# A change to a kernel

A Trainium2 kernel in raw Bass. Each change is traced through the code before it is run; then its result is given, and at the end why.

## The inputs

From the reference program:

~~~python
D_MODEL = 1024
BATCH = 1
SEQ = 512
DEPTH = 1
CHUNK = 64
Q_BLOCK = 128
N_MEM = 256
HEAD_DIM = 64
A_HEADS = 4
A_QK_DIM = HEAD_DIM
A_V_DIM = 2 * HEAD_DIM
B_HEADS = 8
B_DIM = HEAD_DIM
B_LEFT_CHUNKS = 8
B_BAND = B_LEFT_CHUNKS + 1
REL_CLIP = 128
C_HEADS = 4
C_DIM = 128
D_FF = 2816
ROPE_THETA = 10000.0
EPS = 1e-6
NEG = -1e30
N_BRANCH = 3
A_Q = A_HEADS * 2 * A_QK_DIM
A_V = A_HEADS * A_V_DIM
B_W = B_HEADS * B_DIM
C_W = C_HEADS * C_DIM
BRANCH_W = 512
IN_COLS = 2 * A_Q + A_V + 3 * B_W + C_W
_first_inputs = first_inputs
_narrow_inputs = first_inputs
MEM_LEN = 256
NSA_HEADS = 16
NSA_KV_GROUPS = 4
NSA_HPG = NSA_HEADS // NSA_KV_GROUPS
CMP_LEN = 32
CMP_STRIDE = 16
CMP_HIDDEN = 256
SEL_BLOCK = 64
SEL_TOPK = 8
WINDOW = 512
ROPE_THETA_2 = 500000.0
ROPE_DIM = HEAD_DIM // 4
RNN_WIDTH = D_MODEL
RNN_BLOCKS = 16
RNN_BLOCK_DIM = RNN_WIDTH // RNN_BLOCKS
CONV_WIDTH = 4
RGLRU_C = 8.0
XATTN_HEADS = 4
XATTN_WIDTH = XATTN_HEADS * HEAD_DIM
D_FF_2 = 4 * D_MODEL
def setup_inputs(seed=0):
    out = dict(first_inputs(seed))
    for name, value in second_inputs(seed + 1).items():
        if name != "x":
            out[name + "_2"] = value
    return out
def setup_inputs(seed=0):
    import zlib
    import numpy as np
    out = dict(_drawn_inputs(seed))
    spreads = {}
    factors = {'mem_2': 8.0,
     'g_mix_2': 8.0,
     'w_in_2': 8.0,
     'cmp_pos_k_2': 8.0,
     'cmp_pos_v_2': 64.0,
     'w_cmp_k1_2': 8.0,
     'w_cmp_k2_2': 8.0,
     'w_cmp_v1_2': 8.0,
     'w_cmp_v2_2': 8.0,
     'conv_w_2': 64.0,
     'conv_b_2': 64.0,
     'w_rg_a_2': 64.0,
     'b_rg_a_2': 64.0,
     'w_rg_i_2': 64.0,
     'b_rg_i_2': 64.0,
     'rg_lambda_2': 64.0,
     'g_mem_2': 8.0,
     'w_mem_kv_2': 8.0,
     'w_xo_2': 8.0,
     'w_o_2': 8.0,
     'g_mlp_2': 64.0,
     'g_final_2': 8.062,
     'w_up_2': 6.456,
     'w_down_2': 5.896}
    for name, (base, spread) in spreads.items():
        noise = np.random.default_rng([zlib.crc32(name.encode()), seed]).standard_normal(out[name].shape)
        drawn = base * np.exp(spread * noise) if base else spread * noise
        out[name] = __import__('jax').numpy.asarray(drawn.astype(out[name].dtype))
    for name, factor in factors.items():
        out[name] = (out[name] * factor).astype(out[name].dtype)
    return out
~~~

## The kernel

This version passes the check below. Parts that the changes do not touch are left out, as marked.

~~~python
import math
from contextlib import ExitStack
import numpy as np
import concourse.bass as bass
from concourse import mybir
F32 = mybir.dt.float32
F32R = mybir.dt.float32r
ACT = mybir.ActivationFunctionType
ALU = mybir.AluOpType
AX = mybir.AxisListType
P = 128
T = 512
TT = T // P
D = 1024
DC = D // P
MEM = 256
MT = MEM // P
# ... lines 18 to 26 left out
VEC_COLS = {}
# ... lines 28 to 37 left out
NVEC = _at
# ... lines 39 to 47 left out
NCST = _at
# ... lines 49 to 52 left out
        at, n = CST_COLS[name]
# ... lines 54 to 56 left out
    chunk, causal = np.zeros((P, T), f), np.zeros((P, T), f)
# ... lines 58 to 81 left out
def build(nc, a, out):
    ctx = ExitStack()
    with ctx:
        sem = lambda name: ctx.enter_context(nc.semaphore(name))
# ... lines 86 to 99 left out
        cst = place("cst", [P, NCST])
# ... lines 101 to 103 left out
        xT = place("xT", [P, DC, T])
        hH = place("hH", [P, DC, T], F32R)
        hL = place("hL", [P, DC, T], F32R)
# ... lines 107 to 111 left out
        mv = place("mv", [P, MT, 512])
        m2kT = place("m2kT", [P, 2, MEM])
        m2v = place("m2v", [P, MT, 256])
        norm_at = top[0]
        sqb = [place(f"sqb{s}", [P, T]) for s in range(2)]
        acc = place("acc", [P, T])
        htmp = [place(f"htmp{s}", [P, T]) for s in range(2)]
        diag = place("diag", [P, TT, P])
# ... lines 120 to 122 left out
        vec = place("vec", [P, NVEC])
        st = place("st", [P, 96])
        nst = place("nst", [P, 3, TT, 8])
        eps = place("eps", [P, 1])
        gs = place("gs", [P, 8])
        lamw = place("lamw", [P, 8])
# ... lines 129 to 136 left out
        bias = place("bias", [P, T], at=S_at + 8192)
# ... lines 138 to 142 left out
        def V(name, c=0, n=1):
            at, _ = VEC_COLS[name]
            return vec[:, at + c:at + c + n]
# ... lines 146 to 151 stand in the diff
        tkM = place("tkM", [P, MT, 512])
        xin = place("xin", [P, TT, D], at=top[0])
# ... lines 154 to 157 left out
        act_t = [place(f"act_t{s}", [P, T]) for s in range(2)]
# ... lines 159 to 225 left out
        yx = place("yx", [P, DC, T])
        y2H = place("y2H", [P, DC, T], F32R, at=arena + 40960)
# ... lines 228 to 234 stand in the diff
        w_lo = [sem(f"w_lo{s}") for s in range(2)]
        slot0_used = sem("slot0_used")
        mm_full = [sem(f"mm_full{b}") for b in range(8)]
        mm_free = [sem(f"mm_free{b}") for b in range(8)]
        pool_cst = sem("pool_cst")
        dve_step, act_step = sem("dve_step"), sem("act_step")
        sq_ready, sq_used = sem("sq_ready"), sem("sq_used")
        stat_full, sd_ready, diag_ready, rr_full = sem("stat_full"), sem("sd_ready"), sem("diag_ready"), sem("rr_full")
        h_tmp, h_hi, h_lo = sem("h_tmp"), sem("h_hi"), sem("h_lo")
        g_hi, g_lo, g_prod = sem("g_hi"), sem("g_lo"), sem("g_prod")
        tok_sq, tok_red, tok_sd, tok_ready = sem("tok_sq"), sem("tok_red"), sem("tok_sd"), sem("tok_ready")
        turn_full, turn_free = sem("turn_full"), sem("turn_free")
        def rows(w):
            return w.rearrange("(c p) n -> p c n", p=P)
        def cols_of(w, base, step, n=256):
            return lambda i: rows(w)[:, :, bass.ds(i * step + base, n)]
        stages = {}
        count = {"k": 0, "b": [0] * 8, "s0": 0}
        def stage(name, its, src, shp, banks, rel):
            stages[name] = dict(its=its, src=src, shp=shp, k0=count["k"], m0=list(count["b"]), rel=rel,
                                s0=count["s0"], name=name)
            count["k"] += its
            for b in banks:
# ... lines 258 to 267 stand in the diff
            src = [lambda i, s=s: rows(w)[:, r0:r0 + nk, bass.ds(i * 256 + 128 * s, 128)] for s in range(2)]
            stage(name, its, src, [(nk, 128)] * 2, (0, 2), [0, 2])
        def ffn_stages(n, wg, wu, wd):
            for half, (c0, its, nk) in enumerate(((0, 6, 12), (1536, 5, 10))):
# ... lines 272 to 280 stand in the diff
        for n in range(3):
            wb = a["w_branch"][0, n]
            stage(f"gate{n}", 4, [cols_of(a["w_gate"][0], 1024 * n, 256), cols_of(wb, 0, 256)],
# ... lines 284 to 298 left out
        for half in range(2):
# ... lines 300 to 309 left out
        def chunk(t, c):
            return t[:, c, :]
        def f32(ap):
            return ap.bitcast(F32)
        NORMS = ("ffn1", "mix", "ffn2", "final", "g_mix", "g_mlp", "g_final")
        NORM = {n: j for j, n in enumerate(NORMS)}
        HSET = {n: j for j, n in enumerate(("ffn1", "mix", "y1", "ffn2", "g_mix", "y2", "g_mlp"))}
        GAIN = {"ffn1": "ffn1_norm", "mix": "mix_norm", "ffn2": "ffn2_norm", "final": "final_norm",
                "g_mix": "g_mix", "g_mlp": "g_mlp", "g_final": "g_final"}
        G0, at = {}, 0
# ... lines 320 to 323 left out
        for n, tiles, chunks in (("mk", MT, 4), ("m2", 0, 2), ("aq", 4, 4), ("ak", 4, 4), ("oa", 0, 4), ("bq", 4, 4),
                                 ("bk", 4, 4), ("cq", 4, 4), ("q0", 4, 4), ("q1", 4, 4), ("kk", 4, 4)):
# ... lines 326 to 328 left out
        red0, at = {}, 0
# ... lines 330 to 337 left out
        xt_ready, x_turned, mem_norm_ready, mem_lo, mem_turned, mem_hi, mem_sd, mem_sq = (sem(x) for x in (
# ... lines 339 to 346 left out
        silu_done, gate_done, merge_done = sem("silu_done"), sem("gate_done"), sem("merge_done")
# ... lines 348 to 350 left out
        for n, its, steps, turns, maps, groups in (("A", 2, 16, 8, 2, 2), ("B", 4, 8, 8, 4, 1), ("C", 2, 8, 8, 2, 2),
                                                   ("N0", 2, 36, 36, 18, 2), ("N1", 2, 36, 36, 18, 2),
                                                   ("X", 2, 8, 8, 4, 1)):
            attn_at[n] = dict(its=its, n=steps, S0=atc[0], T0=atc[1], M0=atc[2], O0=atc[3], turns=turns, maps=maps, groups=groups)
            atc = [atc[0] + its * steps, atc[1] + its * turns, atc[2] + its * maps, atc[3] + its * groups]
        s_full, s_taken, s_masked, s_exp, s_norm = (sem(x) for x in ("s_full", "s_taken", "s_masked", "s_exp", "s_norm"))
        t_full, t_free, pv_done, o_free = (sem(x) for x in ("t_full", "t_free", "pv_done", "o_free"))
        bias_ready, pair_ready = sem("bias_ready"), sem("pair_ready")
        oa_sq, oa_sd, oa_ready = (sem(x) for x in ("oa_sq", "oa_sd", "oa_ready"))
        S_RING, T_RING, PV_RING, O_RING = 4, 2, 3, 2
        def load_tile(sp, S, i, s):
            nk, nc_ = S["shp"][s]
            dst = wraw[s][:, 0:nk * nc_].rearrange("p (c n) -> p c n", c=nk)
            sp.dma_start(dst, S["src"][s](i)).then_inc(w_raw[s], 16)
# ... lines 365 to 383 stand in the diff
                sp.wait_ge(out_copied, DC)
                sp.dma_start(out[0, tt * P:(tt + 1) * P, :], xin[:, tt, :]).then_inc(sp_out, 16)
            sp.wait_ge(sp_out, 16 * TT)
        def pool_squares(pool, j, first=False):
# ... lines 388 to 390 left out
            with pool.Fori(0, DC // 2) as i:
                for s in range(2):
                    pool.wait_ge(sq_ready, i * 2 + (8 * j + s + 1))
                    pool.wait_ge(sq_used, i * 2 + (8 * j + s + 2))
                    pool.tensor_tensor(acc[:, :], acc[:, :], sqb[s][:, :], ALU.add).then_inc(sq_used, 1)
        @block.gpsimd
        def _(pool):
            pool.memset(ones[:, :], 1.0).then_inc(pool_cst, 1)
            pool.memset(eps[:, :], EPS).then_inc(pool_cst, 1)
            pool.memset(kcT[:, :, :], 0.0).then_inc(pool_cst, 1)
            pool.memset(vcp[:, :, :], 0.0).then_inc(pool_cst, 1)
# ... lines 402 to 407 stand in the diff
                    if h < 6:
                        pool.wait_ge(o_free, O_RING + attn_at["B"]["O0"])
# ... lines 410 to 418 left out
            pool.wait_ge(sq_ready, 8 * NORM["final"] + 1)
            for m, a_ in enumerate((acc, acc_g)):
                pool.memset(a_[:, :], 0.0).then_inc(acc_zero, 1)
                pool.wait_ge(acc_zero, NORM["final"] + 1 + m)
            with pool.Fori(0, DC) as i:
                for s, a_ in enumerate((acc, acc_g)):
# ... lines 425 to 431 stand in the diff
                pool.dma_start(w2c[:, m, :, :], a[f"w_cmp_{n}2_2"][0].rearrange("(c p) n -> p c n", p=P)).then_inc(cmp_in, 16)
# ... lines 433 to 476 left out
        def full(S, b, i):
            return i + (S["m0"][b] + 1)
        def free_before(S, b, i):
            return i + (S["m0"][b] + 1)
        def free_after(S, b, i):
            return i + (S["m0"][b] + 2)
# ... lines 483 to 491 left out
        def dve_split(dve, S, s, i):
            if S["name"] == LAST and isinstance(i, int) and i == S["its"] - 1:
                return
            dve.wait_ge(w_hi[s], i + (S["k0"] + 2))
            dve.tensor_tensor(wlo[s][:, :], wraw[s][:, :], f32(whi[s][:, :]), ALU.subtract).then_inc(w_lo[s], 1)
# ... lines 497 to 639 left out
        def dve_attention(dve, order, names, mask_of, gate_of=None):
# ... lines 641 to 694 left out
        def mm3(pe, o, lh, ll, rh, rl, start, stop):
            pe.matmul(o, lh, rh, start=start, stop=False)
            pe.matmul(o, lh, rl, start=False, stop=False)
            return pe.matmul(o, ll, rh, start=False, stop=stop)
        def pe_cols(pe, S, banks, rh, rl, ready, n=T, fresh=False, between={}):
# ... lines 700 to 728 left out
            if fresh:
# ... lines 730 to 733 left out
                else:
                    with pe.Fori(1, S["its"]) as i:
                        body(i)
# ... lines 737 to 757 stand in the diff
                        if ("chunk", k) in between:
                            between["chunk", k]()
                if s == 0 and not outside:
                    mm.then_inc(slot0_used, 1)
# ... lines 762 to 765 left out
        def pe_sums(pe, name):
            j = NORM[name]
            pe.wait_ge(sq_used, 2 + 8 * (j + 1))
            pe_stat(pe, j, acc, 4)
        def pe_spread(pe, n, bank):
            pe.wait_ge(diag_ready, n)
            pe.matmul(ps[bank][:, :], ones[:, :], diag[:, :, :].rearrange("p a b -> p (a b)"), start=True, stop=True).then_inc(rr_full, 1)
        def pe_norm(pe, name):
            pe_sums(pe, name)
            pe_spread(pe, NORM[name] + 1, 5)
        def pe_sums_pair(pe):
            j = NORM["g_mix"]
            pe.wait_ge(sq_used, 2 + 8 * (j + 1))
            for m, a_ in enumerate((acc, acc_g)):
                pe_stat(pe, j, a_, 4 + 3 * m)
# ... lines 781 to 787 stand in the diff
                pe.wait_ge(tok_ready, t0 + tiles)
            for c in range(nchunks):
                if c0 + c >= 4:
                    pe.wait_ge(turn_free, c0 + c - 3)
                for t in range(tiles):
                    mm = pe.transpose(ps[4 + (c0 + c) % 4][:, t * P:(t + 1) * P], cols(t, c), ident)
                mm.then_inc(turn_full, 1)
# ... lines 795 to 805 left out
        def no_wait(pe, s, kc):
# ... lines 807 to 812 left out
        mem_cols = lambda t, c: tkM[:, t, c * P:(c + 1) * P]
        tk_cols = lambda t, c: tk[:, t, c * P:(c + 1) * P]
        k2_cols = lambda t, c: tk2[:, t, c * P:(c + 1) * P]
        def pe_ffn(pe, n, name, between={}):
            for half in range(2):
                pe_cols(pe, stages[f"up{n}{half}"], QUAD, hh, hl, hset_ready(name), fresh=half == 0,
                        between=between if half == 0 else {})
                pe_cols(pe, stages[f"dn{n}{half}"], [(0,), (2,)], gh, gl, gready(f"{n}{half}"))
# ... lines 821 to 827 left out
        def pv_pair(ob, qt, nk, val, src, start=True, stop=True):
# ... lines 829 to 876 left out
        def pe_rg(pe):
            pe.wait_ge(rg_in, 64)
            for c in range(DC):
# ... lines 880 to 882 left out
                for m in range(2):
# ... lines 884 to 921 stand in the diff
            pe_toks(pe, stages["ak"], 0, hH, hL, no_wait)
            pe_turn(pe, "aq", tk_cols, 4)
            pe_toks(pe, stages["av"], 0, hH, hL, no_wait)
# ... lines 925 to 928 left out
            pe_toks(pe, stages["bq"], 0, hH, hL, no_wait)
# ... lines 930 to 1004 left out
            for s in range(2):
                pe.wait_ge(w_lo[s], S["k0"] + 1)
                for g in range(4):
# ... lines 1008 to 1013 left out
                    mm.then_inc(mm_full[b], 1)
            pe_cols(pe, stages["m2g"], QUAD, hh, hl, no_wait)
            pe_cols(pe, stages["wo2"], QUAD, lambda i, s, kc: y2H[:, kc, :], lambda i, s, kc: y2L[:, kc, :],
                    hset_ready("y2"), fresh=True)
            for half in range(2):
                pe_cols(pe, stages[f"mu{half}"], QUAD, hh, hl, hset_ready("g_mlp"), fresh=half == 0,
                        between={} if half else {("chunk", 3): lambda: pe_sums(pe, "g_mlp"),
                                                 ("chunk", 7): lambda: pe_spread(pe, NORM["g_mlp"] + 1, 5)})
# ... lines 1022 to 1028 stand in the diff
                    mm = pe.transpose(ps[6 + c % 2][:, t * P:(t + 1) * P], htmp[c % 2][:, t * P:(t + 1) * P], ident)
                mm.then_inc(out_turned, 1)
        def act_norm_scale(act, name):
# ... lines 1032 to 1046 stand in the diff
            return vec[:, bass.ds(c + VEC_COLS[GAIN[name]][0], 1)]
        def act_hi(act, name, c):
            act.activation(hH[:, c, :], xT[:, c, :], ACT.Copy, scale=gain_of(name, c)).then_inc(h_hi, 1)
        def act_sq(act, j, c, i=0):
            act.wait_ge(sq_used, i * 2 + (8 * j + c + 1))
            act.activation(sqb[c % 2][:, :], xT[:, i * 2 + c, :], ACT.Square).then_inc(sq_ready, 1)
        def act_ffn_up(act, n, half):
            S = stages[f"up{n}{half}"]
# ... lines 1055 to 1067 stand in the diff
                    act.activation(gH[:, i * 2 + g, :], prod[g][:, :], ACT.Copy).then_inc(g_hi, 1)
                act_split(act, S, 1, i)
            loop(act, S["its"], body)
        def act_down(act, key, j=None, nxt=None):
# ... lines 1072 to 1092 left out
        def act_quad(act, name, evac, after=None):
            S = stages[name]
            def body(i):
                for b in range(4):
                    act.wait_ge(mm_full[b], full(S, b, i))
# ... lines 1098 to 1102 left out
            loop(act, S["its"], body)
        def act_tok_norm(act, name, tiles, heads, tkb):
# ... lines 1105 to 1120 stand in the diff
                act.wait_ge(tok_red, r0 + t + 1)
                act.activation(nst[:, 1, t, 0:heads], nst[:, 0, t, 0:heads],
                               ACT.Sqrt, bias=eps[:, 0:1], scale=heads / 512.0).then_inc(tok_sd, 1)
            if name == "cq":
                act_split(act, S, 1, 0)
        def act_turned(act, name, n, dst, scale=1.0, w=T):
            _, c0 = PREP[name]
            for c in range(n):
                act.wait_ge(turn_full, c0 + c + 1)
                act.activation(dst(c), ps[4 + (c0 + c) % 4][:, 0:w], ACT.Copy, scale=scale).then_inc(turn_free, 1)
        def act_plain_toks(act, name, i, dst, tiles=TT, src=lambda t: ps[t][:, :], r_at=None):
            S = stages[name]
            for t in range(tiles):
                r = {} if r_at is None else {"scale": st[:, r_at + t:r_at + t + 1]}
                act.wait_ge(mm_full[t], full(S, t, i))
                act.activation(dst(t), src(t), ACT.Copy, **r).then_inc(mm_free[t], 1)
            act_split(act, S, 1, i)
        @block.scalar
# ... lines 1139 to 1176 stand in the diff
            act.wait_ge(lam_sum, 1)
            act.activation(lamw[:, 2:4], lamw[:, 0:2], ACT.Exp).then_inc(lam_exp, 1)
            act_norm_scale(act, "mix")
# ... lines 1180 to 1348 left out
            for half in range(2):
                S = stages[f"mu{half}"]
                def body(i, S=S, half=half):
                    g0 = 16 * half
                    k0 = G0[f"m{half}"]
# ... lines 1354 to 1366 left out
        def dve_norm_scale(dve, order, name):
            j = NORM[name]
            dve.wait_ge(sd_ready, j + 1)
            order(dve.reciprocal(st[:, 4:8], st[:, 0:4]))
            dve.tensor_tensor(diag[:, :, :], ident.unsqueeze(1).broadcast_to([P, TT, P]),
                              st[:, 4:8].unsqueeze(2).broadcast_to([P, TT, P]), ALU.mult).then_inc(diag_ready, 1)
            dve.wait_ge(rr_full, j + 1)
        def dve_factor(dve, order, name):
            dve.wait_ge(sd_ready, NORM[name] + 1)
# ... lines 1376 to 1441 stand in the diff
            else:
                order.loop(S["its"], steps, body)
        def dve_quad(dve, name, work=None):
            S = stages[name]
            def body(i):
                for b in range(4):
                    if work:
                        work(i, b)
                    if b % 2 == 1:
                        dve_split(dve, S, b // 2, i)
            loop(dve, S["its"], body)
        def dve_tok_norm(dve, order, name, tiles, heads, tkb, rope=None):
# ... lines 1454 to 1459 stand in the diff
                dve.tensor_reduce(nst[:, 0, t, 0:heads], sqb[t % 2][:, :].rearrange("p (h d) -> p h d", h=heads), AX.X, ALU.add).then_inc(tok_red, 1)
            if name != "cq":
                dve_split(dve, S, 1, 0)
# ... lines 1463 to 1469 stand in the diff
                    dve.tensor_tensor(v, v, r, ALU.mult).then_inc(tok_ready, 1)
# ... lines 1471 to 1482 left out
        def dve_tok_rope(dve, order, name, stage_name, i):
            S = stages[stage_name]
            for t in range(TT):
# ... lines 1486 to 1490 left out
                for n, (x_, f_) in enumerate(((x1, c_), (x2, s_), (x2, c_), (x1, s_))):
                    ins = dve.tensor_tensor(rn[n][:, :, :], x_, f_, ALU.mult)
# ... lines 1493 to 1499 left out
        def _(dve):
# ... lines 1501 to 1503 left out
            dve.memset(st[:, 88:89], 0.0).then_inc(t_free, T_RING)
# ... lines 1505 to 1511 stand in the diff
            dve.tensor_tensor(V("g_mix", 0, 8), V("g_mix", 0, 8), V("final_norm", 0, 8), ALU.mult)
            order(dve.tensor_tensor(V("lam", 0, 64), V("lam", 0, 64), V("lam", 64, 64), ALU.mult))
# ... lines 1514 to 1547 stand in the diff
            cos_, sin_ = (C(n).rearrange("p (q d) -> p q d", q=TT) for n in ("cosA", "sinA"))
            for r, (n, scale) in enumerate((("a_qg", HD ** -0.5), ("a_kg", 1.0))):
                g_ = lambda a_, b_: V(n, a_, b_).unsqueeze(1).broadcast_to([P, TT, b_])
# ... lines 1551 to 1592 left out
            for n in range(3):
                S = stages[f"gate{n}"]
                def body(i, S=S, n=n):
# ... lines 1596 to 1600 left out
                    for g in range(2):
# ... lines 1602 to 1606 left out
                        if n:
                            dve.wait_ge(mm_free[2 + g], free_after(S, 2 + g, i))
                            ins = dve.tensor_tensor(yc, yc, gt[g][:, :], ALU.add)
# ... lines 1610 to 1630 left out
            dve_h_lo(dve, "ffn2", DC - 1)
            dve_factor(dve, order, "ffn2")
# ... lines 1633 to 1639 stand in the diff
            dve.wait_ge(stat_full, j + 2)
# ... lines 1641 to 1827 left out
    vec = np.zeros((P, NVEC), np.float32)
    def put(name, a):
        at, n = VEC_COLS[name]
# ... lines 1831 to 1834 left out
    for name, src in (("ffn1_norm", "ffn1_norm"), ("mix_norm", "mix_norm"), ("mem_norm", "mem_norm"),
                      ("ffn2_norm", "ffn2_norm"), ("final_norm", "final_norm"), ("g_mix", "g_mix_2"),
                      ("g_mem", "g_mem_2"), ("g_mlp", "g_mlp_2"), ("g_final", "g_final_2"), ("a_sub", "a_sub_norm"),
                      ("c_q", "c_q_norm"), ("c_k", "c_k_norm"), ("b_gate", "b_gate"), ("conv_w", "conv_w_2"),
                      ("conv_b", "conv_b_2"), ("b_rg_a", "b_rg_a_2"), ("b_rg_i", "b_rg_i_2"), ("rg_lambda", "rg_lambda_2"),
                      ("pos_k", "cmp_pos_k_2"), ("pos_v", "cmp_pos_v_2")):
        put(name, by_chunk(g[src]))
    for name, src in (("b_q", "b_q_norm"), ("b_k", "b_k_norm")):
# ... lines 1843 to 1848 left out
    at = np.clip(np.arange(P)[:, None] + T - P - np.arange(T)[None, :], -P, P) + P
# ... lines 1850 to 1863 left out
~~~

## The check

Each version is built for the chip and then run in the instruction-level simulator with its race detector on. The run must end, and the outputs must be finite and agree with the reference within bounds. A version can fail by a data race, a semaphore race, a deadlock, NaN or inf, wrong values, a read of memory that it has not written, or a refusal by the build. The simulator fills memory that was never written with NaN and refuses most reads of bytes that still belong to an earlier tile. The race detector takes semaphore waits and drains, with what follows from them, as order. Queue order serves between TensorE's matmuls and transposes, except in the row-tile case below; on another engine it does not order a compute instruction's write after an earlier compute instruction's read, whatever the distance. It also counts as data races, when nothing orders them, two engines on one PSUM bank and 32-partition quadrant, reads included; two matmuls from different row tiles of one tiling mode into one bank and quadrant; and two Pool instructions in which different Q7 cores both read or both write the same 16 partitions, the cores being counted from each operand's start partition. A wait on an engine's compute instruction covers its earlier compute instructions. Most reads of SBUF or PSUM bytes last written under another tensor's name are refused, padding included.

## Change 1, to the kernel above

~~~diff
--- before.py
+++ after.py
@@ -146,6 +146,7 @@
         ident = C("ident")
         rb_at = CST_COLS["cosA"][0]
         Rb = cst[:, rb_at:rb_at + T]
+        Rb1 = diag[:, :, :].rearrange("p a b -> p (a b)")
         memx = [place(f"memx{m}", [P, MT, D]) for m in range(2)]
         mH = [place(f"mH{m}", [P, DC, MEM], F32R) for m in range(2)]
         mL = [place(f"mL{m}", [P, DC, MEM], F32R) for m in range(2)]
@@ -228,7 +229,7 @@
         y2L = place("y2L", [P, DC, T], F32R, at=arena + 57344)
         assert top[0] <= arena + 16384 + 8192 + 16384 + 8192
         ps = [ctx.enter_context(nc.psum_tensor(f"ps{b}", [P, T], F32)) for b in range(8)]
-        cst_in, x_in = sem("cst_in"), sem("x_in")
+        ident_in, vec_in, cst_in, x_in = sem("ident_in"), sem("vec_in"), sem("cst_in"), sem("x_in")
         mem_in = [sem(f"mem_in{m}") for m in range(2)]
         w_raw = [sem(f"w_raw{s}") for s in range(2)]
         w_hi = [sem(f"w_hi{s}") for s in range(2)]
@@ -258,10 +259,11 @@
                 count["b"][b] += its
             if rel[0] is None:
                 count["s0"] += its
-        def tok_stage(name, its, w, c0, step=512):
+        def tok_stage(name, its, w, c0, step=512, b0=0):
             src = [lambda i, h=h: rows(w)[:, 4 * h:4 * h + 4, bass.ds(i * step + c0, 512)] for h in range(2)]
             n_banks = MT if name in ("mk", "mv", "m2") else TT
-            stage(name, its, src, [(4, 512)] * 2, range(n_banks), [None, n_banks - 1])
+            stage(name, its, src, [(4, 512)] * 2, range(b0, b0 + n_banks), [None, b0 + n_banks - 1])
+            stages[name]["b0"] = b0
         def quad_stage(name, its, w, c0, step=512, off=256):
             stage(name, its, [cols_of(w, c0, step), cols_of(w, c0 + off, step)], [(8, 256)] * 2, range(4), [1, 3])
         def down_stage(name, its, w, r0, nk):
@@ -272,9 +274,9 @@
                 stage(f"up{n}{half}", its, [cols_of(wg, c0, 256), cols_of(wu, c0, 256)], [(8, 256)] * 2, range(4), [1, 3])
                 down_stage(f"dn{n}{half}", 4, wd, 12 * half, nk)
         W2 = a["w_in_2"][0]
-        tok_stage("mk", 1, a["w_mem_kv"][0], 0)
+        tok_stage("mk", 1, a["w_mem_kv"][0], 0, b0=2)
         tok_stage("mv", 1, a["w_mem_kv"][0], 512)
-        tok_stage("m2", 1, a["w_mem_kv_2"][0], 0)
+        tok_stage("m2", 1, a["w_mem_kv_2"][0], 0, b0=2)
         ffn_stages(1, a["ffn1_wg"][0], a["ffn1_wu"][0], a["ffn1_wd"][0])
         for n, name in enumerate(("aq", "ak", "av", "bq", "bk", "bv", "cq")):
             tok_stage(name, 1, a["w_in"][0], 512 * n)
@@ -365,19 +367,28 @@
         block = ctx.enter_context(nc.Block())
         @block.sync
         def _(sp):
-            for m, name in enumerate(("mem", "mem_2")):
+            def memory(m, name):
                 sp.dma_start(memx[m][:, :, :], a[name][0].rearrange("(m p) d -> p m d", p=P)).then_inc(mem_in[m], 16)
-                if m == 0:
-                    sp.dma_start(cst[:, :], a["cst"]).then_inc(cst_in, 16)
-                    sp.dma_start(vec[:, :], a["vec"]).then_inc(cst_in, 16)
-            for h in range(2):
+            def tokens(h):
                 sp.dma_start(xin[:, 2 * h:2 * h + 2, :],
                              a["x"][0].rearrange("(m p) d -> p m d", p=P)[:, 2 * h:2 * h + 2, :]).then_inc(x_in, 16)
+            sp.dma_start(cst[:, 0:P], a["cst"][:, 0:P]).then_inc(ident_in, 16)
+            memory(0, "mem")
+            sp.dma_start(vec[:, :], a["vec"]).then_inc(vec_in, 16)
+            for s in range(2):
+                load_tile(sp, stages["mk"], 0, s)
+            memory(1, "mem_2")
+            for s in range(2):
+                tokens(s)
+                sp.wait_ge(w_lo[s], stages["mv"]["k0"])
+                load_tile(sp, stages["mv"], 0, s)
+            sp.dma_start(cst[:, P:NCST], a["cst"][:, P:NCST]).then_inc(cst_in, 16)
             for S in stages.values():
+                if S["name"] in ("mk", "mv"):
+                    continue
                 def body(i, S=S):
                     for s in range(2):
-                        if S["k0"]:
-                            sp.wait_ge(w_lo[s], i + S["k0"])
+                        sp.wait_ge(w_lo[s], i + S["k0"])
                         load_tile(sp, S, i, s)
                 loop(sp, S["its"], body)
             for tt in range(TT):
@@ -402,6 +413,7 @@
             pool.memset(diag[:, 0, 0:2], 0.0).then_inc(sq_used, 2)
             pool_squares(pool, 0)
             pool_squares(pool, 1)
+            pool.wait_ge(cst_in, 16)
             for h in range(8 + 2):
                 if h >= 2:
                     b = bias4[(h - 2) % 4]
@@ -425,7 +437,7 @@
                     pool.wait_ge(sq_ready, i * 2 + (8 * NORM["final"] + s + 1))
                     pool.wait_ge(sq_used, i * 2 + (8 * NORM["final"] + s + 2))
                     pool.tensor_tensor(a_[:, :], a_[:, :], sqb[s][:, :], ALU.add).then_inc(sq_used, 1)
-            pool.wait_ge(h_tmp, 16)
+            pool.wait_ge(h_tmp, 8)
             pool.dma_start(spill, xT[:, :, :].rearrange("p c t -> p (c t)")).then_inc(spilled, 16)
             for m, n in enumerate("kv"):
                 pool.dma_start(w1c[m][:, :, :], a[f"w_cmp_{n}1_2"][0].rearrange("(m p) n -> p m n", p=P)).then_inc(cmp_in, 16)
@@ -737,21 +749,22 @@
             else:
                 loop(pe, S["its"], body)
         def pe_toks(pe, S, i, lh, ll, ready, tiles=TT, fresh=False, between={}):
+            b0 = S["b0"]
             for s in range(2):
                 pe.wait_ge(w_lo[s], i + (S["k0"] + 1))
                 outside = fresh and s == 0
                 for n in range(4 * tiles):
                     k, t = (n // tiles, n % tiles) if outside else (n % 4, n // 4)
                     if s == 0 and k == 0:
-                        pe.wait_ge(mm_free[t], free_before(S, t, i))
+                        pe.wait_ge(mm_free[b0 + t], free_before(S, b0 + t, i))
                     kc = 4 * s + k
                     if t == 0:
                         ready(pe, s, kc)
                     a_, b_ = lh[:, kc, t * P:(t + 1) * P], ll[:, kc, t * P:(t + 1) * P]
                     wh, wl = whi[s][:, k * 512:(k + 1) * 512], wlo[s][:, k * 512:(k + 1) * 512]
-                    mm = mm3(pe, ps[t][:, :], a_, b_, wh, wl, kc == 0, kc == 7)
+                    mm = mm3(pe, ps[b0 + t][:, :], a_, b_, wh, wl, kc == 0, kc == 7)
                     if kc == 7:
-                        mm.then_inc(mm_full[t], 1)
+                        mm.then_inc(mm_full[b0 + t], 1)
                     if outside and t == tiles - 1:
                         if k == 3:
                             mm.then_inc(slot0_used, 1)
@@ -781,7 +794,7 @@
         def pe_turn(pe, name, cols, nchunks, tiles=TT, src=None):
             t0, c0 = PREP[name]
             if name == "m2":
-                pe.wait_ge(mm_free[1], free_after(stages["m2"], 1, 0))
+                pe.wait_ge(mm_free[3], free_after(stages["m2"], 3, 0))
             elif name == "oa":
                 pe.wait_ge(oa_ready, 4)
             else:
@@ -884,38 +897,47 @@
                     pe.matmul(ps[4 + 2 * (c % 2) + m][:, :], wrg[m][:, c, :], xc[:, c, :], start=True, stop=True).then_inc(rg_full, 1)
         @block.tensor
         def _(pe):
-            pe.wait_ge(cst_in, 32)
-            pe.wait_ge(x_in, 32)
-            for c in range(DC):
-                if c >= 2:
-                    pe.wait_ge(xt_ready, c - 1)
-                for t in range(TT):
-                    mm = pe.transpose(ps[6 + c % 2][:, t * P:(t + 1) * P], xin[:, t, c * P:(c + 1) * P], ident)
-                mm.then_inc(x_turned, 1)
-            for m in range(2):
-                pe.wait_ge(mem_norm_ready, m + 1)
-                for c in range(0, DC, 2):
-                    n = 4 * m + c // 2
-                    if n >= 4:
-                        pe.wait_ge(mem_lo, 2 * (n - 3))
+            def turn_memory(m):
+                pe.wait_ge(mem_in[m], 16)
+                for n in range(4):
+                    if m:
+                        pe.wait_ge(mem_lo, 2 * n + 2)
                     for d in range(2):
                         for t in range(MT):
-                            mm = pe.transpose(ps[n % 4][:, (2 * d + t) * P:(2 * d + t + 1) * P],
-                                              memx[m][:, t, (c + d) * P:(c + d + 1) * P], ident)
+                            mm = pe.transpose(ps[4 + n][:, (2 * d + t) * P:(2 * d + t + 1) * P],
+                                              memx[m][:, t, (2 * n + d) * P:(2 * n + d + 1) * P], ident)
                     mm.then_inc(mem_turned, 1)
+            def turn_tokens(c):
+                if c < 4:
+                    pe.wait_ge(mem_lo, 8 + 2 * c + 2)
+                else:
+                    pe.wait_ge(turn_free, c - 3)
+                for t in range(TT):
+                    mm = pe.transpose(ps[4 + c % 4][:, t * P:(t + 1) * P], xin[:, t, c * P:(c + 1) * P], ident)
+                mm.then_inc(x_turned, 1)
             def mem_ready(m):
                 def ready(pe_, s, kc):
                     pe_.wait_ge(mem_lo, 8 * m + kc + 1)
                 return ready
-            pe.wait_ge(mem_lo, 16)
-            pe_toks(pe, stages["mk"], 0, mH[0], mL[0], mem_ready(0), MT, fresh=True)
-            pe_toks(pe, stages["mv"], 0, mH[0], mL[0], no_wait, MT)
+            pe.wait_ge(ident_in, 16)
+            turn_memory(0)
+            pe_toks(pe, stages["mk"], 0, mH[0], mL[0], mem_ready(0), MT, fresh=True,
+                    between={("chunk", 3): lambda: turn_memory(1)})
+            pe.wait_ge(x_in, 32)
+            pe_toks(pe, stages["mv"], 0, mH[0], mL[0], no_wait, MT, fresh=True,
+                    between={("chunk", c): lambda c=c: turn_tokens(c) for c in range(4)})
+            pe.wait_ge(xt_ready, 4)
             pe_turn(pe, "mk", mem_cols, 4, MT)
-            pe_toks(pe, stages["m2"], 0, mH[1], mL[1], no_wait, MT)
-            pe_turn(pe, "m2", mem_cols, 2, MT)
-            pe.wait_ge(turn_free, 6)
-            pe_norm(pe, "ffn1")
-            pe_ffn(pe, 1, "ffn1")
+            pe_toks(pe, stages["m2"], 0, mH[1], mL[1], mem_ready(1), MT, fresh=True,
+                    between={("chunk", c): lambda c=c: turn_tokens(4 + c) for c in range(4)})
+            def turn_m2():
+                pe.wait_ge(xt_ready, 6)
+                pe_turn(pe, "m2", mem_cols, 2, MT)
+            def sum_tokens():
+                pe.wait_ge(turn_free, 6)
+                pe_sums(pe, "ffn1")
+            pe_ffn(pe, 1, "ffn1", {("chunk", 1): turn_m2, ("chunk", 3): sum_tokens,
+                                   ("chunk", 7): lambda: pe_spread(pe, NORM["ffn1"] + 1, 5)})
             pe_toks(pe, stages["aq"], 0, hH, hL, hset_ready("mix"), fresh=True,
                     between={("chunk", 2): lambda: pe_sums(pe, "mix")})
             pe_spread(pe, NORM["mix"] + 1, 5)
@@ -1022,7 +1044,7 @@
                 pe_cols(pe, stages[f"md{half}"], [(0,), (2,)], gh, gl, gready(f"m{half}"))
             pe_norm(pe, "g_final")
             for c in range(DC):
-                pe.wait_ge(h_tmp, 16 + c + 1)
+                pe.wait_ge(h_tmp, 8 + c + 1)
                 if c >= 2:
                     pe.wait_ge(out_copied, c - 1)
                 for t in range(TT):
@@ -1032,15 +1054,6 @@
             j = NORM[name]
             act.wait_ge(stat_full, j + 1)
             act.activation(st[:, 0:4], ps[4][:, 0:4], ACT.Sqrt, bias=eps[:, 0:1], scale=1.0 / D).then_inc(sd_ready, 1)
-        def act_hset(act, name, src_ready, src):
-            j = HSET[name]
-            for c in range(DC):
-                src_ready(c)
-                act.activation(hH[:, c, :], src(c), ACT.Copy).then_inc(h_hi, 1)
-        def act_norm(act, name):
-            act_norm_scale(act, name)
-            j = NORM[name]
-            act_hset(act, name, lambda c: act.wait_ge(h_tmp, 8 * j + c + 1), lambda c: htmp[c % 2][:, :])
         def gain_of(name, c):
             if isinstance(c, int):
                 return V(GAIN[name], c)
@@ -1055,13 +1068,8 @@
             g0 = G0[f"{n}{half}"]
             def body(i):
                 for g in range(2):
-                    if n == 2:
-                        act.wait_ge(mm_free[g], free_after(S, g, i))
-                        act.activation(act_t[g][:, :], act_t[g][:, :], ACT.Silu).then_inc(silu_done, 1)
-                    else:
-                        act.wait_ge(mm_full[g], full(S, g, i))
-                        act.wait_ge(mm_free[2 + g], free_before(S, 2 + g, i))
-                        act.activation(act_t[g][:, :], ps[g][:, :], ACT.Silu).then_inc(mm_free[g], 1)
+                    act.wait_ge(mm_free[g], free_after(S, g, i))
+                    act.activation(act_t[g][:, :], act_t[g][:, :], ACT.Silu).then_inc(silu_done, 1)
                 act_split(act, S, 0, i)
                 for g in range(2):
                     act.wait_ge(mm_free[2 + g], free_after(S, 2 + g, i))
@@ -1105,16 +1113,20 @@
             S = stages[name]
             t0, _ = PREP[name]
             r0 = red0[name]
-            act.wait_ge(sq_used, 2 + 8 * (1 if name == "mk" else NORM["mix"] + 1))
+            b0 = S["b0"]
+            if name == "mk":
+                act.wait_ge(mem_norm_ready, 1)
+            else:
+                act.wait_ge(sq_used, 2 + 8 * (NORM["mix"] + 1))
             if name == "aq":
                 act.wait_ge(diag_ready, NORM["mix"] + 1)
             for t in range(tiles):
-                r = {} if name == "mk" else {"scale": st[:, 4 + t:5 + t]}
-                act.wait_ge(mm_full[t], full(S, t, 0))
+                at = (72 if name == "mk" else 4) + t
+                act.wait_ge(mm_full[b0 + t], full(S, b0 + t, 0))
                 if r0 + t >= 2:
                     act.wait_ge(tok_red, r0 + t - 1)
-                act.activation(sqb[t % 2][:, :], ps[t][:, :], ACT.Square, **r).then_inc(tok_sq, 1)
-                act.activation(tkb[:, t, :], ps[t][:, :], ACT.Copy, **r).then_inc(mm_free[t], 1)
+                act.activation(sqb[t % 2][:, :], ps[b0 + t][:, :], ACT.Square, scale=st[:, at:at + 1]).then_inc(tok_sq, 1)
+                act.activation(tkb[:, t, :], ps[b0 + t][:, :], ACT.Copy, scale=st[:, at:at + 1]).then_inc(mm_free[b0 + t], 1)
             if name != "cq":
                 act_split(act, S, 1, 0)
             for t in range(tiles):
@@ -1139,38 +1151,48 @@
         def _(act):
             act.wait_ge(pool_cst, 4)
             order = Order(act, act_step)
-            for m in range(2):
+            act.activation(lamw[:, 7:8], eps[:, 0:1], ACT.Sqrt)
+            def mem_squares(m):
                 act.wait_ge(mem_in[m], 16)
                 for t in range(MT):
                     order(act.activation(prod_junk[:, 0:D], memx[m][:, t, :], ACT.Square, accum_out=st[:, 64 + 2 * m + t:65 + 2 * m + t]))
-                act.activation(st[:, 68 + 2 * m:70 + 2 * m], st[:, 64 + 2 * m:66 + 2 * m], ACT.Sqrt, bias=eps[:, 0:1], scale=1.0 / D).then_inc(mem_sd, 1)
-            act.wait_ge(cst_in, 32)
-            for c in range(DC):
-                act.wait_ge(xt_ready, c + 1)
-                act_sq(act, 0, c)
+            def mem_his(m, c0, c1):
+                for c in range(c0, c1):
+                    act.wait_ge(mem_turned, 4 * m + c // 2 + 1)
+                    act.activation(mH[m][:, c, :], ps[4 + c // 2][:, (c % 2) * MEM:(c % 2 + 1) * MEM], ACT.Copy,
+                                   scale=V("mem_norm" if m == 0 else "g_mem", c)).then_inc(mem_hi, 1)
+            def token_his(c0, c1):
+                for c in range(c0, c1):
+                    act.wait_ge(xt_ready, c + 1)
+                    act_hi(act, "ffn1", c)
+                    act_sq(act, 0, c)
+            mem_squares(0)
+            act.wait_ge(vec_in, 16)
             for s in range(2):
                 act.wait_ge(w_raw[s], 16)
                 act.activation(whi[s][:, :], wraw[s][:, :], ACT.Copy).then_inc(w_hi[s], 1)
-            for m in range(2):
-                for c in range(DC):
-                    n = 4 * m + c // 2
-                    act.wait_ge(mem_turned, n + 1)
-                    act.activation(mH[m][:, c, :], ps[n % 4][:, (c % 2) * MEM:(c % 2 + 1) * MEM], ACT.Copy,
-                                   scale=V("mem_norm" if m == 0 else "g_mem", c)).then_inc(mem_hi, 1)
+                mem_his(0, 4 * s, 4 * s + 4)
+            mem_squares(1)
+            act.activation(st[:, 68:72], st[:, 64:68], ACT.Sqrt, bias=eps[:, 0:1], scale=1.0 / D).then_inc(mem_sd, 1)
             act_split(act, stages["mk"], 0, 0)
+            mem_his(1, 0, 8)
             act_tok_norm(act, "mk", MT, 4, tkM)
+            token_his(0, 2)
             act_split(act, stages["mv"], 0, 0)
-            act_plain_toks(act, "mv", 0, lambda t: mv[:, t, :], MT)
+            token_his(2, 4)
+            act_plain_toks(act, "mv", 0, lambda t: mv[:, t, :], MT, r_at=72)
             act_turned(act, "mk", 4, lambda c: mkT[:, c, :], V("c_k"), MEM)
+            token_his(4, 8)
             act_split(act, stages["m2"], 0, 0)
             S = stages["m2"]
             for t in range(MT):
-                act.wait_ge(mm_full[t], full(S, t, 0))
-                act.activation(m2v[:, t, :], ps[t][:, 256:512], ACT.Copy)
-                act.activation(tkM[:, t, 0:256], ps[t][:, 0:256], ACT.Copy).then_inc(mm_free[t], 1)
+                r = st[:, 74 + t:75 + t]
+                act.wait_ge(mm_full[2 + t], full(S, 2 + t, 0))
+                act.activation(m2v[:, t, :], ps[2 + t][:, 256:512], ACT.Copy, scale=r)
+                act.activation(tkM[:, t, 0:256], ps[2 + t][:, 0:256], ACT.Copy, scale=r).then_inc(mm_free[2 + t], 1)
             act_split(act, S, 1, 0)
             act_turned(act, "m2", 2, lambda c: m2kT[:, c, :], 1.0, MEM)
-            act_norm(act, "ffn1")
+            act_norm_scale(act, "ffn1")
             for half in range(2):
                 act_ffn_up(act, 1, half)
                 act_down(act, f"dn1{half}", NORM["mix"] if half else None, "mix" if half else None)
@@ -1376,66 +1398,46 @@
             order(dve.reciprocal(st[:, 4:8], st[:, 0:4]))
             dve.tensor_tensor(diag[:, :, :], ident.unsqueeze(1).broadcast_to([P, TT, P]),
                               st[:, 4:8].unsqueeze(2).broadcast_to([P, TT, P]), ALU.mult).then_inc(diag_ready, 1)
-        def dve_spread(dve, order, n):
+        def dve_spread(dve, order, n, to=Rb):
             dve.wait_ge(rr_full, n)
-            order(dve.tensor_copy(Rb, ps[5][:, :]))
+            order(dve.tensor_copy(to, ps[5][:, :]))
         def dve_h_lo(dve, name, c):
             dve.wait_ge(h_hi, c + (8 * HSET[name] + 1))
             dve.scalar_tensor_tensor(hL[:, c, :], xT[:, c, :], gain_of(name, c), f32(hH[:, c, :]),
                                      ALU.mult, ALU.subtract).then_inc(h_lo, 1)
-        def dve_lo(dve, j, c, src):
-            dve.wait_ge(h_hi, 8 * j + c + 1)
-            dve.tensor_tensor(hL[:, c, :], src, f32(hH[:, c, :]), ALU.subtract).then_inc(h_lo, 1)
-        def dve_norm(dve, order, name):
-            dve_norm_scale(dve, order, name)
-            dve_norm_chunks(dve, name)
-        def dve_norm_chunks(dve, name):
-            j = HSET[name]
-            for c in range(DC + 1):
-                if c < DC:
-                    if c >= 2:
-                        dve.wait_ge(h_lo, 8 * j + c - 1)
-                    dve.scalar_tensor_tensor(htmp[c % 2][:, :], xT[:, c, :], V(GAIN[name], c), ps[5][:, :],
-                                             ALU.mult, ALU.mult).then_inc(h_tmp, 1)
-                if c:
-                    dve_lo(dve, j, c - 1, htmp[(c - 1) % 2][:, :])
         def dve_ffn_up(dve, n, half):
             S = stages[f"up{n}{half}"]
             g0 = G0[f"{n}{half}"]
             def body(i):
-                if n == 2:
-                    for g in range(2):
-                        dve.wait_ge(mm_full[g], full(S, g, i))
-                        dve.wait_ge(mm_free[2 + g], free_before(S, 2 + g, i))
-                        dve.tensor_tensor(act_t[g][:, :], ps[g][:, :], Rb, ALU.mult).then_inc(mm_free[g], 1)
+                for g in range(2):
+                    dve.wait_ge(mm_full[g], full(S, g, i))
+                    dve.wait_ge(mm_free[2 + g], free_before(S, 2 + g, i))
+                    dve.tensor_tensor(act_t[g][:, :], ps[g][:, :], Rb1 if n == 1 else Rb, ALU.mult).then_inc(mm_free[g], 1)
                 dve_split(dve, S, 0, i)
                 for g in range(2):
                     dve.wait_ge(mm_full[2 + g], full(S, 2 + g, i))
-                    if n == 2:
-                        dve.wait_ge(silu_done, i * 2 + (g0 - G0["20"] + g + 1))
-                    else:
-                        dve.wait_ge(mm_free[g], free_after(S, g, i))
+                    dve.wait_ge(silu_done, i * 2 + (g0 + g + 1))
                     dve.tensor_tensor(prod[g][:, :], act_t[g][:, :], ps[2 + g][:, :], ALU.mult).then_inc(mm_free[2 + g], 1)
                 for g in range(2):
                     dve.wait_ge(g_hi, i * 2 + (g0 + g + 1))
                     dve.tensor_tensor(gL[:, i * 2 + g, :], prod[g][:, :], f32(gH[:, i * 2 + g, :]), ALU.subtract).then_inc(g_lo, 1)
                 dve_split(dve, S, 1, i)
             loop(dve, S["its"], body)
-        def dve_down(dve, order, key, scale, nxt=None, factor=False):
+        def dve_down(dve, order, key, scale, nxt=None, factor=None):
             S = stages[key]
             def body(i):
                 for s in range(2):
                     dve.wait_ge(mm_full[2 * s], full(S, 2 * s, i))
                     x_ = xT[:, i * 2 + s, :]
                     src = ps[2 * s][:, :]
-                    if factor:
+                    if factor is not None:
                         src = htmp[s][:, :]
-                        order(dve.tensor_tensor(src, ps[2 * s][:, :], Rb, ALU.mult))
+                        order(dve.tensor_tensor(src, ps[2 * s][:, :], factor, ALU.mult))
                     dve.scalar_tensor_tensor(x_, src, scale, x_, ALU.mult, ALU.add).then_inc(mm_free[2 * s], 1)
                     dve_split(dve, S, s, i)
                     if nxt is not None:
                         dve_h_lo(dve, nxt, i * 2 + s)
-            steps = 2 if factor else 0
+            steps = 0 if factor is None else 2
             if S["name"] == LAST:
                 order.loop(S["its"] - 1, steps, body)
                 body(S["its"] - 1)
@@ -1454,6 +1456,7 @@
             S = stages[name]
             t0, _ = PREP[name]
             r0 = red0[name]
+            b0 = S["b0"]
             d = 512 // heads
             for t in range(tiles):
                 dve.wait_ge(tok_sq, r0 + t + 1)
@@ -1463,7 +1466,7 @@
             for t in range(tiles):
                 dve.wait_ge(tok_sd, r0 + t + 1)
                 order(dve.reciprocal(nst[:, 2, t, 0:heads], nst[:, 1, t, 0:heads]))
-                dve.wait_ge(mm_free[t], free_after(S, t, 0))
+                dve.wait_ge(mm_free[b0 + t], free_after(S, b0 + t, 0))
                 v = tkb[:, t, :].rearrange("p (h d) -> p h d", h=heads)
                 r = nst[:, 2, t, 0:heads].unsqueeze(2).broadcast_to([P, heads, d])
                 if rope is None:
@@ -1505,7 +1508,7 @@
             dve.memset(st[:, 89:90], 0.0).then_inc(pv_done, PV_RING)
             dve.memset(st[:, 90:91], 0.0).then_inc(o_free, O_RING)
             dve.memset(st[:, 91:92], 0.0).then_inc(g_prod, 2)
-            dve.wait_ge(cst_in, 32)
+            dve.wait_ge(vec_in, 16)
             dve.tensor_scalar(gs[:, 0:1], V("a_sub"), 1.0 - LAMBDA_INIT, None, ALU.mult)
             dve.tensor_scalar(gs[:, 1:2], V("b_q"), HD ** -0.5, None, ALU.mult)
             dve.tensor_scalar(gs[:, 2:3], V("c_q"), P ** -0.5, None, ALU.mult)
@@ -1514,34 +1517,43 @@
             order(dve.tensor_tensor(V("lam", 128, 64), V("lam", 128, 64), V("lam", 192, 64), ALU.mult))
             dve.tensor_reduce(lamw[:, 0:1], V("lam", 0, 64), AX.X, ALU.add)
             dve.tensor_reduce(lamw[:, 1:2], V("lam", 128, 64), AX.X, ALU.add).then_inc(lam_sum, 1)
-            for m in range(2):
-                dve.wait_ge(mem_sd, m + 1)
-                order(dve.reciprocal(st[:, 72 + 2 * m:74 + 2 * m], st[:, 68 + 2 * m:70 + 2 * m]))
-                for t in range(MT):
-                    ins = dve.tensor_scalar(memx[m][:, t, :], memx[m][:, t, :], st[:, 72 + 2 * m + t:73 + 2 * m + t], None, ALU.mult)
-                ins.then_inc(mem_norm_ready, 1)
-            for c in range(DC):
+            def mem_los(m, c0, c1):
+                for c in range(c0, c1):
+                    dve.wait_ge(mem_hi, 8 * m + c // 2 * 2 + 2)
+                    dve.scalar_tensor_tensor(mL[m][:, c, :], ps[4 + c // 2][:, (c % 2) * MEM:(c % 2 + 1) * MEM],
+                                             V("mem_norm" if m == 0 else "g_mem", c), f32(mH[m][:, c, :]),
+                                             ALU.mult, ALU.subtract).then_inc(mem_lo, 1)
+            def token_chunk(c):
                 dve.wait_ge(x_turned, c + 1)
-                dve.tensor_copy(xT[:, c, :], ps[6 + c % 2][:, :]).then_inc(xt_ready, 1)
+                dve.tensor_copy(xT[:, c, :], ps[4 + c % 4][:, :]).then_inc(xt_ready, 1)
             for s in range(2):
                 dve.wait_ge(w_hi[s], 1)
                 dve.tensor_tensor(wlo[s][:, :], wraw[s][:, :], f32(whi[s][:, :]), ALU.subtract).then_inc(w_lo[s], 1)
-            for m in range(2):
-                for c in range(DC):
-                    n = 4 * m + c // 2
-                    dve.wait_ge(mem_hi, 2 * n + 2)
-                    dve.scalar_tensor_tensor(mL[m][:, c, :], ps[n % 4][:, (c % 2) * MEM:(c % 2 + 1) * MEM],
-                                             V("mem_norm" if m == 0 else "g_mem", c), f32(mH[m][:, c, :]),
-                                             ALU.mult, ALU.subtract).then_inc(mem_lo, 1)
+                mem_los(0, 4 * s, 4 * s + 4)
+            dve.wait_ge(mem_sd, 1)
+            dve.reciprocal(st[:, 72:76], st[:, 68:72]).then_inc(mem_norm_ready, 1)
             dve_split(dve, stages["mk"], 0, 0)
+            mem_los(1, 0, 8)
             dve_tok_norm(dve, order, "mk", MT, 4, tkM)
-            for n in ("mv", "m2"):
-                for s in range(2):
-                    dve_split(dve, stages[n], s, 0)
-            dve_norm(dve, order, "ffn1")
+            for c in range(4):
+                token_chunk(c)
+            dve_split(dve, stages["mv"], 0, 0)
+            for c in range(4):
+                dve_h_lo(dve, "ffn1", c)
+            dve_split(dve, stages["mv"], 1, 0)
+            for c in range(4, 8):
+                token_chunk(c)
+                if c > 4:
+                    dve_h_lo(dve, "ffn1", c - 1)
+            dve_split(dve, stages["m2"], 0, 0)
+            dve_h_lo(dve, "ffn1", 7)
+            dve_split(dve, stages["m2"], 1, 0)
+            dve_factor(dve, order, "ffn1")
+            dve_spread(dve, order, NORM["ffn1"] + 1, Rb1)
             for half in range(2):
                 dve_ffn_up(dve, 1, half)
-                dve_down(dve, order, f"dn1{half}", 0.5, "mix" if half else None)
+                dve_down(dve, order, f"dn1{half}", 0.5, "mix" if half else None, factor=Rb1)
+            dve.wait_ge(cst_in, 16)
             dve.wait_ge(lam_exp, 1)
             order(dve.tensor_tensor(lamw[:, 4:5], lamw[:, 3:4], lamw[:, 2:3], ALU.subtract))
             dve.tensor_scalar(gs[:, 3:4], lamw[:, 4:5], -LAMBDA_INIT, None, ALU.add)
@@ -1633,7 +1645,7 @@
             dve_spread(dve, order, NORM["ffn2"] + 1)
             for half in range(2):
                 dve_ffn_up(dve, 2, half)
-                dve_down(dve, order, f"dn2{half}", 0.5, "g_mix" if half else None, factor=True)
+                dve_down(dve, order, f"dn2{half}", 0.5, "g_mix" if half else None, factor=Rb)
             j = NORM["final"]
             dve.wait_ge(sd_ready, j + 1)
             order(dve.reciprocal(st[:, 4:8], st[:, 0:4]))
~~~

### Trace

1. Hunks in order.
- `Rb1`: a view of `diag`, [P, 512].
- New semaphores `ident_in`, `vec_in`.
- `tok_stage` gains `b0`; mk and m2 move to banks 2, 3, while mv stays on 0, 1.
- SP: ident columns first, `mem`, `vec`, mk weights, `mem_2`, x halves and mv weights, then the rest of `cst`.
- Pool: waits `cst_in` before the bias loop; its `h_tmp` wait drops from 16 to 8.
- `pe_toks` and `pe_turn`: bank indices use `b0`.
- PE prologue: memory and token transposes go to banks 4 to 7 inside the mk, mv, m2 and up10 streams.
- PE tail: `h_tmp` 8 + c + 1.
- ACT: norm helpers removed, silu done in place for both FFNs, memory scale taken from `st[:, 72:76]`, prologue reordered.
- DVE: norm helpers removed, `Rb1` factor in FFN 1, prologue reordered, `cst_in` waited after FFN 1.

2. Weight loads. mk has k0 = 0, mv 1, m2 2. SP loads mk without a wait, then waits `w_lo[s]` ≥ 1 before mv overwrites `wraw[s]`. `w_lo[s]` = 1 is the DVE subtract that reads `wraw`, itself after `w_hi[s]` ≥ 1, so ACT's read is covered too. m2 waits `w_lo[s]` ≥ 2, and the skipped names are exactly mk and mv. `w_raw[s]` has one DMA in flight at a time. `x_in` has two, but PE asks for the full 32.

3. Are constants read before they land? PE waits `ident_in`, ACT and DVE wait `vec_in`, Pool waits `cst_in`, and DVE waits `cst_in` before `cosA`. The split assumes that ident is columns 0 to 127 of `cst`; the offset table is left out. `dve_factor("ffn1")` uses ident, after `sd_ready`, which descends from PE's `ident_in`. `Rb` aliases `cosA`, so writing it before the late DMA would be destroyed; FFN 1 writes `Rb1` instead, which avoids that.

4. Banks 4 to 7. Memory 0 fills bank 4 + n. ACT reads both halves (`mem_hi`), and DVE waits `8 * m + c // 2 * 2 + 2`: for c = 0, both ACT reads of the bank are done, so the two never read one bank together. That matters, since reads by two engines in one bank and quadrant count as a collision per the Trainium skill's PSUM page. Memory 1 waits `mem_lo` ≥ 2n + 2: 2, 4, 6, 8. Tokens 0 to 3 wait 10, 12, 14, 16. The mk turn follows `xt_ready` ≥ 4. Tokens 4 to 7 wait `turn_free` 1 to 4. The m2 turn uses banks 4, 5 after `xt_ready` ≥ 6. Its own waits are 1 and 2, already met. `pe_sums` writes bank 4 after `turn_free` ≥ 6, and the spread uses bank 5 after that. Every reuse is gated.

5. Banks 0 to 3. mk on 2, 3: m0 = 0, needs `mm_free` ≥ 1. mv on 0, 1: m0 = 0, needs 1. m2 on 2, 3: m0 = 1, needs 2, given by mk's Copy. up10: banks 0, 1 need 2 and banks 2, 3 need 3. ACT's m2 copies increment `mm_free[2 + t]`. `pe_turn` m2 waits `mm_free[3]` ≥ 3, the last m2 copy into `tkM`. `dve_tok_norm` uses `b0` as well. Stages reaching `pe_toks` by another constructor would lack `b0`; those definitions are partly left out.

6. Can the prologue deadlock? PE mk chunk 3 increments `slot0_used` and then enters `turn_memory(1)`, which needs `mem_lo` 8, from DVE's first loop. ACT's first loop needs only memory 0. ACT runs `mem_squares(1)` and gives `mem_sd`; DVE gives `mem_norm_ready`, and after `act_split(mk, 0)` makes mv slot 0. DVE then needs `mem_his(1)`, which ACT performs next. PE mk slot 1 finishes, ACT evacuates banks 2, 3, and `act_split(mk, 1)` feeds the split inside `dve_tok_norm`.

7. Next: mv slot 0 needs `w_lo[0]` = 2, present before `mem_los(1)`. Tokens 0 to 3 are turned; ACT `token_his(0, 2)` needs `xt_ready` 2, which DVE supplies after mk normalisation, itself needing only ACT work already passed. `dve_split(mv, 0)` follows ACT's split. `dve_h_lo` 2, 3 need `token_his(2, 4)`, before ACT's mv evacuation. `dve_split(mv, 1)` follows that evacuation, so both m2 slots are ready before `token_chunk(4)`. PE's token 4 transpose needs mk turned, which ACT does before `token_his(4, 8)`. No cycle arises.

8. Into up10: its slots come from the two m2 splits. Chunk 1 needs ACT's m2 copies, which precede nothing from up10. Chunk 3 needs `turn_free` 6 and `sq_used` 10 (2 + 8), and chunk 7 needs `diag_ready` 1, given after ACT's `act_norm_scale`. DVE waits `rr_full` 1 and only then up10's `mm_full`. The order closes.

9. `sqb` changes users. mk squares write slots 0, 1 first, and the token squares follow; the old `sq_used` wait in `act_tok_norm` is gone for mk. Can `act_sq` 0 overwrite an unreduced slot? The second loop of `act_tok_norm` waits `tok_red` for both tiles, so DVE's reductions are finished.

10. `diag` as `Rb1`. PE's matmul reads `diag`, `rr_full` ≥ 1 follows it, then DVE copies bank 5 in through `order`. Same tensor name. The mix factor rewrites `diag` only after `sd_ready` 2, which descends from ACT squares of `xT` chunks updated by dn11, so the DVE factor reads are earlier instructions covered by that wait. Pool's early memset of `diag` is ordered through `sq_used`, the sums and `sd_ready`.

11. FFN arithmetic and counts. Silu receives gate times `Rb1`; the up product lacks the factor, and `dve_down` multiplies it in: correct. FFN 1 makes 2 × (6 + 5) = 22 silus, so `silu_done` becomes absolute with g0; this matches if `G0["20"]` is 22, its table being left out. Rewriting `act_t[g]` next trip waits `mm_free[2 + g]`, the product that read it. `prod` is rewritten after `silu_done`, whose chain passes a later DVE instruction than the `gL` read.

12. `h_tmp`: the removed ffn1 norm gave 8, so final thresholds falling by 8 agree. `h_hi` and `h_lo` still get 8 for ffn1. The part of the final DVE and ACT code that may wait on `h_tmp` is left out.

13. Memory scale. `st[:, 72:74]` serves mk and mv, 74:76 serves m2, one value per token row; the row scale commutes with the projection. `mem_norm_ready` is waited before mk's evacuation and covers the later ACT reads. `tkM` is overwritten by m2 after ACT has seen `turn_full` 4. `st[:, 64:68]` is complete through `order` before Sqrt.

14. `xin` may share bytes with `act_t`; `act_t` is first written after up10's `mm_full`, which follows all token transposes on PE. The `x` loads had no wait in the old order, so `prod_junk` gains no new overlap in time with them.

15. No fault was found. The riskiest new access is `Rb1` over `diag`, closed by `dve.wait_ge(rr_full, n)`. What remains open is the omitted lines (ident offset, `b0` users, `G0`, final `h_tmp` users). The forecast is a pass.

Verdict before the run: it passes the check (chance of passing: 80 in 100).

### Result

The version passed the check. It also gave the right result on a Trainium2 chip.

## Why change 1 passed

A near version failed with a data race:

~~~text
PsumBankConflict: PSUM bank conflict (core 0): DVE READ(ps4) and the earlier Activation READ(ps4) both use PSUM bank 4, partitions 0-31, and nothing orders them: the earlier instruction is Activation instruction #6 and engine DVE is only synchronized with Activation instructions through #5.
Prior Instruction I-8931 : ACT Activation wait:S[mem_turned]>=1 out=[dt.float32r@mH0_89_set+256:[[2048, 128], [1, 256]]] in=[dt.float32@ps4_set+256:[[512, 128], [1, 256]], 0, dt.float32@vec_70_set+17:[[581, 128], [1, 1]], 0] func=ActivationFunctionType.Copy  update:S[mem_hi]++1
[cut]
~~~

From that version to this one:

~~~diff
--- before.py
+++ after.py
@@ -1520,5 +1520,5 @@
             def mem_los(m, c0, c1):
                 for c in range(c0, c1):
-                    dve.wait_ge(mem_hi, 8 * m + c + 1)
+                    dve.wait_ge(mem_hi, 8 * m + c // 2 * 2 + 2)
                     dve.scalar_tensor_tensor(mL[m][:, c, :], ps[4 + c // 2][:, (c % 2) * MEM:(c % 2 + 1) * MEM],
                                              V("mem_norm" if m == 0 else "g_mem", c), f32(mH[m][:, c, :]),
~~~

The place that the near version broke was the split of memory chunks. `turn_memory` packs two 256-column chunks into each of banks 4 to 7. ACT reads each half to make `mH`, and DVE reads the same halves to make `mL`.

In `mem_los`, `dve.wait_ge(mem_hi, 8 * m + c // 2 * 2 + 2)` makes DVE wait until both ACT reads of the bank are done. For m = 0, chunks 0 and 1 wait 2, and chunks 6 and 7 wait 8. For m = 1 the first wait is 10.

The near version differs only there, with `8 * m + c + 1`. Chunk 0 then waits 1. The message names ACT I-8931, which writes `mH0` at element 256 from `ps4` at element 256, so it is chunk 1. DVE is synchronised only through Activation #5, and that read is #6. The DVE instruction carries no id; it is likely the `mL` subtract of chunk 0.

The deciding rule is in the message: two engines reading one bank and quadrant need an order. The Trainium skill's PSUM page agrees, counting reads against reads at disjoint columns as `PSUM_COLLISION` on trn2. The near version on a chip: not run.

The trace in hindsight. Step 4 decided it: it recounted the `mem_hi` wait, saw that both ACT reads precede DVE, and gave the read-against-read rule. Its other waits recount: `mem_lo` 2, 4, 6, 8, then 10, 12, 14, 16.

Step 1 is false in "inside the mk, mv, m2 and up10 streams": memory 0 is turned before the mk stream, and up10 hosts the m2 turn of `tkM`, with no memory or token transpose. It is also false that the bank indices in `pe_turn` use `b0`: the diff puts a literal 3 there, in `mm_free[3]`, and `b0` is read in `pe_toks`, `act_tok_norm` and `dve_tok_norm`.

Step 8 is wrong in its words that ACT's m2 copies "precede nothing from up10": they wait on no matmul from up10, but up10's banks 2 and 3 wait for them, as step 5 counts.

Step 3 (column range of `ident`), step 5 (other users of `b0`), step 11 (`G0["20"]` as 22) and step 12 (final `h_tmp` users) rested on left-out lines. The pass settles these doubts as far as they bear on the check.

To carry over. To be checked when two engines each read halves of one PSUM bank in the same quadrant: the second engine's wait counts every read of that bank by the first that is not itself held behind the second engine's read, not just the read of its own half.
